# A change to a kernel

A Trainium2 kernel in raw Bass for eight cores. Each change is traced through the code before it is run; then its result is given, and at the end why.

## The inputs

From the reference program:

~~~python
D_MODEL = 2048
BATCH = 16
SEQ = 256
DEPTH = 1
DEC_BATCH = 2
DEC_SEQ = 1024
GRID_W = 64
N_DIR = 2
A_W = D_MODEL // 2
B_W = D_MODEL - A_W
DK_A = 128
DV_A = 128
H_A = A_W // DV_A
DV_B = 256
DK_B = DV_B // 2
H_B = B_W // DV_B
CONV_W = 3
CHUNK = 64
FFN = 4 * D_MODEL
EPS = 1e-6
SPLIT_SIZES = (3 * A_W, A_W, N_DIR * H_A, N_DIR * H_A,
               H_B * DK_B, H_B * DK_B, B_W, B_W, N_DIR * H_B, N_DIR * H_B)
PROJ_W = sum(SPLIT_SIZES)
def setup_inputs(seed: int = 0) -> dict:
    key = jax.random.key(seed)
    ks = jax.random.split(key, 32)
    nrm = jax.random.normal
    d = D_MODEL
    dt = jnp.exp(jax.random.uniform(ks[17], (DEPTH, N_DIR, H_A), minval=np.log(1e-3), maxval=np.log(1e-1)))
    return {
        'x_prompt': nrm(ks[0], (BATCH, SEQ, d), jnp.float32),
        'x_sample': nrm(ks[1], (DEC_BATCH, DEC_SEQ, d), jnp.float32),
        'state_delta': 0.05 * nrm(ks[2], (DEC_BATCH, DEPTH, N_DIR, H_A, DK_A, DV_A), jnp.float32),
        'state_mlstm_C': 0.1 * nrm(ks[3], (DEC_BATCH, DEPTH, N_DIR, H_B, DK_B, DV_B), jnp.float32),
        'state_mlstm_n': 0.1 * nrm(ks[4], (DEC_BATCH, DEPTH, N_DIR, H_B, DK_B), jnp.float32),
        'state_mlstm_m': 0.5 * nrm(ks[5], (DEC_BATCH, DEPTH, N_DIR, H_B), jnp.float32),
        'c': nrm(ks[6], (DEC_BATCH, d), jnp.float32),
        'c_ctx': nrm(ks[7], (d,), jnp.float32),
        'w_ada': 0.5 * d ** -0.5 * nrm(ks[8], (DEPTH, d, 6 * d), jnp.float32),
        'b_ada': 0.01 * nrm(ks[9], (DEPTH, 6 * d), jnp.float32),
        'norm_mix_pre': 1.0 + 0.05 * nrm(ks[10], (DEPTH, d), jnp.float32),
        'norm_mix_post': 1.0 + 0.05 * nrm(ks[11], (DEPTH, d), jnp.float32),
        'norm_ffn_pre': 1.0 + 0.05 * nrm(ks[12], (DEPTH, d), jnp.float32),
        'norm_ffn_post': 1.0 + 0.05 * nrm(ks[13], (DEPTH, d), jnp.float32),
        'w_in': d ** -0.5 * nrm(ks[14], (DEPTH, d, PROJ_W), jnp.float32),
        'conv_w': CONV_W ** -0.5 * nrm(ks[15], (DEPTH, 3 * A_W, CONV_W), jnp.float32),
        'a_log': jnp.log(jax.random.uniform(ks[16], (DEPTH, N_DIR, H_A), minval=1.0, maxval=16.0)),
        'dt_bias': dt + jnp.log(-jnp.expm1(-dt)),
        'norm_a': 1.0 + 0.05 * nrm(ks[18], (DEPTH, DV_A), jnp.float32),
        'mlstm_ibias': -1.0 + 0.1 * nrm(ks[19], (DEPTH, N_DIR, H_B), jnp.float32),
        'mlstm_fbias': jax.random.uniform(ks[20], (DEPTH, N_DIR, H_B), minval=3.0, maxval=6.0),
        'norm_b': 1.0 + 0.05 * nrm(ks[21], (DEPTH, DV_B), jnp.float32),
        'w_out': d ** -0.5 * nrm(ks[22], (DEPTH, d, d), jnp.float32),
        'w_ffn1': d ** -0.5 * nrm(ks[23], (DEPTH, d, FFN), jnp.float32),
        'w_ffn2': FFN ** -0.5 * nrm(ks[24], (DEPTH, FFN, d), jnp.float32),
    }
~~~

## The kernel

This version passes the check below. Parts that the changes do not touch are left out, as marked.

~~~python
import numpy as np
import concourse.bass as bass
import concourse.mybir as mybir
from concourse.bass_utils import run_bass_kernel_spmd
F32 = mybir.dt.float32
BF16 = mybir.dt.bfloat16
F32R = mybir.dt.float32r
AF = mybir.ActivationFunctionType
ALU = mybir.AluOpType
AX = mybir.AxisListType
D = 2048
KC = 16
NT = 1024
NTILE = 8
# ... lines 15 to 24 left out
P_COND, P_BADA, P_NRM, P_CW, P_NAB, P_FLG, P_GP, P_SM, P_MR, NPRM = 0, 16, 112, 176, 248, 251, 253, 301, 309, 312
def make_consts():
# ... lines 27 to 42 left out
    offs, o = {}, 0
    for n in CNAMES:
        offs[n] = (o, c[n].shape[1])
        o += c[n].shape[1]
    return np.ascontiguousarray(np.concatenate([c[n] for n in CNAMES], axis=1)), offs
def fill_of(it):
# ... lines 49 to 66 left out
    if it >= 9:
        g += [(3, 1 + 2 * j, 'f2', ('eb', it - 9, j)) for j in range(4)]
    return sorted(g, key=lambda x: x[0:2])
def count_fill():
    n = {'f0': 0, 'f1': 0, 'f2': 0}
# ... lines 72 to 74 left out
            pos[g] = n[b]
            bank[g] = b
            n[b] += 1
    return pos, bank
# ... lines 79 to 85 stand in the diff
            at = (8 * it + s, 7)
            if g[0] in col and g[2] == 0:
                w.append((('in', col[g[0]] + g[1]), at))
            elif g[0] == 'bq' and g[2] == 0:
                w.append((('in', 32 + g[1]), at))
            elif g[0] == 'bk' and g[2] == 0:
                w.append((('in', 36 + g[1]), at))
            elif g[0] in ('bv0', 'bv1') and g[2] == 0:
                w.append((('in', 40 + 2 * g[1] + int(g[0][2])), at))
            elif g[0] in ('bo0', 'bo1') and g[2] == 0:
                w.append((('in', 48 + 2 * g[1] + int(g[0][2])), at))
# ... lines 97 to 128 left out
def build():
    nc = bass.Bass("TRN2", target_bir_lowering=False)
    cat, offs = make_consts()
    NCF = cat.shape[1]
    def din(name, shape):
        return nc.dram_tensor(name, list(shape), F32, kind="ExternalInput").ap()
    def dout(name, shape):
        return nc.dram_tensor(name, list(shape), F32, kind="ExternalOutput").ap()
    xT = din("xT", [D, NT])
    prm = din("prm", [128, NPRM])
    cst = din("cst", [128, NCF])
# ... lines 140 to 143 left out
    w_gate = din("w_gate", [128, 16 * 48])
# ... lines 145 to 147 left out
    st_m = dout("st_m", [8, 4])
    scr_t = nc.dram_tensor("scr_fm", [32, NT], F32)
    scr = scr_t.ap()
    SEMS = {}
    def sem(name):
        if name not in SEMS:
            SEMS[name] = nc.alloc_semaphore(name=name)
        return SEMS[name]
    def sb(name, shape, dtype):
        return nc.alloc_sbuf_tensor(name, list(shape), dtype)
    scopes = []
    def sbs(name, shape, dtype):
        g = nc.sbuf_tensor(name, list(shape), dtype)
        h = g.__enter__()
        scopes[-1].append(g)
        return h
    def close_scope():
        for g in reversed(scopes.pop()):
            g.__exit__(None, None, None)
    CF = sb("cf", [128, NCF], F32)
    PR = sb("prmt", [128, NPRM], F32)
    ONESB = sb("onesb", [128, 128], BF16)
    IDB = sb("identb", [128, 128], BF16)
    EPSC = sb("epsc", [128, 2], F32)
    WB = [sb("wb%d" % i, [128, 16, 128], BF16) for i in range(NR)]
    yT = sb("yT", [128, KC, NT], BF16)
    modT = sb("modT", [128, 96], F32)
    a1 = sb("a1", [128, KC], F32)
# ... lines 176 to 178 left out
    sT = sb("sT", [128, KC], BF16)
    scopes.append([])
    hT = sbs("hT", [128, KC, NT], BF16)
# ... lines 182 to 184 left out
    EMF = sbs("emf", [128, 32], F32)
    negA = sbs("negA", [128, 16], F32)
    EG = sbs("eg", [128, NTILE, 2, 24], F32)
    DS = sbs("ds", [128, NTILE, 104], F32)
    OSS = sbs("oss", [128, NTILE], F32)
    JNK = sbs("jnk", [128, 2, 256], BF16)
    scopes.append([])
    X = sbs("x", [128, KC, NT], F32)
    SQX = [sbs("sqx%d" % i, [128, NT], BF16) for i in range(2)]
# ... lines 194 to 220 stand in the diff
    STG = [sbs("stg%d" % i, [128, 2, 128], F32) for i in range(2)]
    CIN = [sbs("cin%d" % i, [128, 2, 257], F32) for i in range(2)]
    scopes.append([])
    RAW = [sbs("raw%d" % i, [128, NT], F32) for i in range(2)]
    Y3 = [sbs("ycv%d" % i, [128, NT], F32) for i in range(3)]
    VSB = sbs("vsb", [128, NT], BF16)
# ... lines 227 to 232 stand in the diff
    WT = [sbs("wt%d" % i, [128, 2, 128], BF16) for i in range(2)]
    ATT = [sbs("att%d" % i, [128, 2, 128], BF16) for i in range(3)]
    QG = [sbs("qg%d" % i, [128, 2, 128], BF16) for i in range(3)]
    KD = [sbs("kd%d" % i, [128, 2, 128], BF16) for i in range(3)]
# ... lines 237 to 247 left out
    SD = [sbs("sd%d" % i, [128, 2, 128], F32) for i in range(2)]
# ... lines 249 to 293 left out
    PS = {n: nc.alloc_psum_tensor("ps_" + n, [128, 512], F32)
          for n in ('f0', 'f1', 'f2', 'k', 'i', 'j', 's0', 's1')}
    PSD = [PS['s0'], PS['s1']]
    PDC = [PS['i'], PS['j']]
    def cf(name):
        o, n = offs[name]
        return CF[:, o:o + n]
    def par(c0, n=1):
        return PR[:, c0:c0 + n]
    def wb(i):
        return WB[i % NR]
    def pcol(c0, c1, k):
        return PR[:, c0:c1].unsqueeze(1).to_broadcast([128, k, c1 - c0])
# ... lines 307 to 309 left out
        return t[:, ts[0]::ts[1] - ts[0], :] if ts[1] > ts[0] else t[:, ts[0]::ts[1] - ts[0], :][:, 0:2, :]
    def evacuated(e, g):
        e.wait_ge(sem(FBANK[g] + '_fr'), FPOS[g] + 1)
# ... lines 313 to 330 stand in the diff
        e.memset(EPSC[:, 1:2], 1.0).then_inc(sem('cons'), 1)
        for i in range(ADA1 + NR):
            if i >= NR:
# ... lines 334 to 341 stand in the diff
            if kc % 2 == 0:
                e.wait_ge(sem('sqa'), kc // 2 + 1)
            else:
                e.wait_ge(sem('sqd'), kc // 2 + 1)
            e.matmul(PS['i'][:], ONESB[:], SQX[kc % 2][:, 0:512], start=kc == 0, stop=kc == 15)
            e.matmul(PS['j'][:], ONESB[:], SQX[kc % 2][:, 512:1024], start=kc == 0, stop=kc == 15).then_inc(sem('nx'), 1)
        e.wait_ge(sem('st'), 1)
# ... lines 349 to 399 stand in the diff
        e.activation(sT[:], par(P_COND, 16), AF.Silu).then_inc(sem('st'), 1)
        for kc in range(0, 16, 2):
            if kc % 4 == 0:
                e.wait_ge(sem('x%d' % (kc // 4)), 16)
            if kc >= 2:
                e.wait_ge(sem('nx'), kc - 1)
            e.activation(SQX[0][:], X[:, kc, :], AF.Square).then_inc(sem('sqa'), 1)
        e.wait_ge(sem('nx'), 16)
        e.activation(RVX[:, 0:512], PS['i'][:], AF.Ln, scale=1.0 / D, bias=EPSC[:, 0:1]).then_inc(sem('lnx'), 1)
        e.activation(RVX[:, 512:1024], PS['j'][:], AF.Ln, scale=1.0 / D, bias=EPSC[:, 0:1]).then_inc(sem('lnx'), 1)
# ... lines 410 to 527 stand in the diff
        WAT.setdefault(WL[i - NR][1], []).append(i)
    FILL = {}
    for it in range(-1, 13):
# ... lines 531 to 537 stand in the diff
            if 0 <= m < NA:
                h, (t0, t1) = m // 8, tiles(m)
                if m >= 2:
                    e.wait_ge(sem('ga'), m - 1)
                    e.wait_ge(sem('geb'), m - 1)
                for d, t in ((0, t0), (1, t1)):
                    src = bass.AP(scr_t, (16 * d + 8 + h) * NT + t * 128, [[0, 128], [-8 * NT, 2], [1, 128]])
                    e.dma_start(BC[m % 2][:, d], src).then_inc(sem('bc%d' % (m % 2)), 16)
            if -4 <= n < 60 and n % 8 == 4:
                h = n // 8 + 1
                if h >= 2:
                    for d in range(2):
                        e.wait_ge(sem('sd%d' % d), 16 * (h - 2) + 2)
                e.dma_start(SD[h % 2][:], sdelta[:, h].rearrange("d p n -> p d n")).then_inc(sem('sdl%d' % (h % 2)), 16)
# ... lines 552 to 558 left out
            if 0 <= m < NA and m % 2 == 1:
                h, s, q = m // 8, m % 8, m // 2
                for d in range(2):
                    e.wait_ge(sem('sd%d' % d), 2 * m + 3)
# ... lines 563 to 570 left out
    def pool_mix(e):
        for n in SLOTS:
            it, s = n // 8, n % 8
            h = it + 1
            for u in range(8):
# ... lines 576 to 584 left out
                if 0 <= n < NA and u == 3:
# ... lines 586 to 592 left out
                    idb = cf('ident').unsqueeze(1).to_broadcast([128, 2, 128])
# ... lines 594 to 606 left out
                for i in WAT.get((n, u), []):
                    e.wait_ge(sem(WDONE[i - NR][0]), WDONE[i - NR][1])
                    key = WL[i][0]
                    e.dma_start(wb(i)[:].rearrange("p k n -> p (k n)"), wsrc[key[0]][key[1]]).then_inc(sem('w%d' % (i % NR)), 16)
    def pe_fill(e, n, u):
        it, s = n // 8, n % 8
        if it <= 10:
            for s0, u0, bank, g in fill_of(it):
# ... lines 615 to 629 left out
                elif kind == 'm':
# ... lines 631 to 644 left out
                    ins.then_inc(sem('w_done' if j < 7 else bank + '_ps'), 1)
        for g in FILL.get((n, u), []):
# ... lines 647 to 679 left out
            elif kind == 'btk':
# ... lines 681 to 683 left out
                for i in range(4):
                    t = 4 * half + i
                    ins = e.transpose(PS[bank][:, i * 128:i * 128 + 128], KBF[:, t * 128:t * 128 + 128], cf('ident'))
                ins.then_inc(sem(bank + '_ps'), 1)
            elif kind == 'btv':
                e.wait_ge(sem(bank + '_fr'), FPOS[g])
                evacuated(e, ('bv1', h, 0))
                evacuated(e, ('bv1', h, 1))
                pb = PS[bank][:].bitcast(BF16)
                for t in range(NTILE):
# ... lines 694 to 706 stand in the diff
                    if ci == 0:
                        e.wait_ge(sem('j_ev'), 7 * m + 7)
                    for d in range(2):
                        e.wait_ge(sem('sd%d' % d), c + 1)
                        e.matmul(PSD[d][:, 0:128], WT[m % 2][:, d, :], SAb[d][:], start=True, stop=True
                                 ).then_inc(sem('ws%d' % d), 1)
                if 0 <= m < NA and u % 4 == 2:
# ... lines 714 to 717 left out
                    for d in range(2):
                        po = slice(64 * (ci if d == 0 else 1 - ci), 64 * (ci if d == 0 else 1 - ci) + 64)
# ... lines 720 to 724 left out
                if NA <= m < NU and u % 4 == 1:
# ... lines 726 to 730 left out
                    for d in range(2):
                        ch = ci if d == 0 else 1 - ci
                        po, tk = slice(64 * ch, 64 * ch + 64), slice(ts[d] * 128, ts[d] * 128 + 128)
# ... lines 734 to 793 left out
                if NA <= m < NU and u == 1:
# ... lines 795 to 802 left out
                    for d in range(2):
                        tk = slice(ts[d] * 128, ts[d] * 128 + 128)
# ... lines 805 to 807 left out
    def act_mix(e):
        def evac_wait(g):
            e.wait_ge(sem(FBANK[g] + '_ps'), FPOS[g] + 1)
        for n in SLOTS:
            it, s = n // 8, n % 8
# ... lines 813 to 818 stand in the diff
                                 )._wait_ge(sem('i_mm'), 6 * m + k).then_inc(sem('i_ev'), 1)
                if 0 <= m < NA and k == 7:
                    if m >= 2:
                        for d in range(2):
                            e.wait_ge(sem('vn%d' % d), 2 * (m - 2) + 2)
                    e.activation(UU[m % 2][:], PS['i'][:, 0:256].rearrange("p (d n) -> p d n", d=2), AF.Copy
# ... lines 825 to 870 left out
                if NA <= m < NU and u % 4 == 3:
# ... lines 872 to 874 left out
                    for d in range(2):
                        ch = ci if d == 0 else 1 - ci
                        po = slice(64 * ch, 64 * ch + 64)
                        e.activation(HB[d][po, ts[d], :], PSD[d][po, 0:256], AF.Copy, scale=TM[d][po, 1:2]
                                     )._wait_ge(sem('tm%d' % d), c + 1).then_inc(sem('hb%d' % d), 1)
                if it <= 7 and u == 0 and 1 <= s <= 3 and h <= 7:
# ... lines 881 to 883 left out
                    e.activation(RAW[(3 * h + i) % 2][:, 512:1024], PS[FBANK[g]][:], AF.Copy).then_inc(sem(FBANK[g] + '_fr'), 1)
# ... lines 885 to 892 left out
                if it <= 7 and u == 4 and s <= 2 and h <= 7:
# ... lines 894 to 898 left out
                    e.activation(RAW[(3 * h + i) % 2][:, 0:512], PS[FBANK[g]][:], AF.Copy).then_inc(sem(FBANK[g] + '_fr'), 1)
# ... lines 900 to 911 left out
                for kind, i, at in (('nq', 0, ((4, 7), (5, 0))), ('nk', 1, ((5, 6), (5, 7)))):
                    for half in range(2):
                        if h <= 7 and (s, u) == at[half]:
# ... lines 915 to 922 left out
                            if half == 1:
                                evacuated(e, (kind, h, 0))
                                evacuated(e, (kind, h, 1))
                                e.activation(RVT[:], RVT[:], AF.Exp, scale=-0.5).then_inc(sem('rv'), 1)
# ... lines 927 to 940 left out
                if 1 <= it <= 8 and s == 2 and u == 5:
                    e.activation(OSS[:], OSS[:], AF.Ln, scale=1.0 / 128, bias=EPSC[:, 0:1])._wait_ge(sem('oss'), 10 * (it - 1) + 8
                                                                                                 ).then_inc(sem('oss'), 1)
                    e.activation(OSS[:], OSS[:], AF.Exp, scale=-0.5)._wait_ge(sem('oss'), 10 * (it - 1) + 9).then_inc(sem('oss'), 1)
                if 0 <= b <= 3:
                    if s == 1 and u == 2:
# ... lines 947 to 952 left out
                        e.activation(KBB[b % 2][:], KBF[:], AF.Copy).then_inc(sem('kbb'), 1)
                    for sl, kind in ((1, 'bv0'), (2, 'bv1'), (3, 'bq'), (4, 'bo0'), (5, 'bo1')):
# ... lines 955 to 960 left out
                        ps = PS[FBANK[g]]
                        if kind[0:2] == 'bv':
                            if b >= 1 and kind == 'bv0' and half == 0:
                                e.wait_ge(sem('f1_ps'), FPOS[('btv', b - 1, 1)] + 1)
                            e.activation(VBR[:, int(kind[2]), tk], ps[:], AF.Copy).then_inc(sem(FBANK[g] + '_fr'), 1)
                        elif kind == 'bq':
# ... lines 967 to 969 left out
                            e.activation(QB[b % 2][:, tk], ps[:], AF.Copy, scale=QSC).then_inc(sem(FBANK[g] + '_fr'), 1)
                        else:
                            if b >= 2 and kind == 'bo0' and half == 0:
                                e.wait_ge(sem('f2_fr'), FPOS[('eb', b - 2, 3)] + 1)
                            e.activation(OG[b % 2][:, int(kind[2]), tk], ps[:], AF.Exp, scale=-1.0).then_inc(sem(FBANK[g] + '_fr'), 1)
                    if s == 6 and u == 1:
                        og = OG[b % 2][:].rearrange("p j n -> p (j n)")
                        e.wait_ge(sem('f1_fr'), FPOS[('bo1', b, 1)] + 1)
                        e.activation(og, og, AF.Ln, bias=EPSC[:, 1:2]).then_inc(sem('og0'), 1)
                        e.activation(og, og, AF.Exp, scale=-1.0)._wait_ge(sem('og0'), b + 1).then_inc(sem('og'), 1)
                if 0 <= b - 1 <= 3 and s == 0 and u == 0:
# ... lines 981 to 983 left out
                    e.activation(VE[(b - 1) % 2][:, :, 128:256], src, AF.Copy).then_inc(sem(FBANK[g] + '_fr'), 1)
# ... lines 985 to 991 left out
                if it >= 9 and s == 2 and u == 5:
                    e.activation(OSS[:], OSS[:], AF.Ln, scale=1.0 / 256, bias=EPSC[:, 0:1])._wait_ge(sem('oss'), 10 * (it - 1) + 8
                                                                                                 ).then_inc(sem('oss'), 1)
                    e.activation(OSS[:], OSS[:], AF.Exp, scale=-0.5)._wait_ge(sem('oss'), 10 * (it - 1) + 9).then_inc(sem('oss'), 1)
# ... lines 996 to 1008 stand in the diff
                    q = m // 2
                    for d in range(2):
                        ch = ci if d == 0 else 1 - ci
                        po = slice(64 * ch, 64 * ch + 64)
                        if u % 4 == 1:
                            if ci == 0:
                                e.wait_ge(sem('i_ev'), 6 * m + 6)
                            e.tensor_tensor(VN[d][po, :], UU[m % 2][po, d, :], PSD[d][po, 0:128], ALU.subtract
# ... lines 1017 to 1036 left out
                        e.tensor_copy(OO[d][po, ts[d], :], PSD[d][po, 128:256]).then_inc(sem('sd%d' % d), 1)
# ... lines 1038 to 1043 left out
                if NA <= m < NU and u % 4 == 2:
                    c, bb, ts = 2 * (m - NA) + ci, m // 8 - 8, tiles(m)
                    q = (m - NA) // 2
                    for d in range(2):
                        ch = ci if d == 0 else 1 - ci
                        po = slice(64 * ch, 64 * ch + 64)
# ... lines 1050 to 1059 left out
                        e.reciprocal(TM[d][po, 1:2], TM[d][po, 0:1])._wait_ge(sem('tma%d' % d), 2 * c + 2).then_inc(sem('tm%d' % d), 1)
                        e.scalar_tensor_tensor(CN[d][:], CN[d][:], eg, PDC[d][:, 0:257], ALU.mult, ALU.add).then_inc(sem('cn%d' % d), 1)
                        if c % 4 == 3:
# ... lines 1063 to 1067 left out
                            if c % 16 < 15:
                                e.tensor_scalar(CNb[d][:, 0:257], CN[d][:], par(P_FLG), None, ALU.mult)
                                e.tensor_scalar(CN[d][:], CN[d][:], par(P_FLG), None, ALU.mult).then_inc(sem('cb%d' % d), 1)
# ... lines 1071 to 1083 left out
                if 0 <= m < NA and k <= 6:
                    e.wait_ge(sem('j_mm'), 7 * m + k)
                    ps = PS['j'][:].rearrange("p (a d n) -> p a d n", a=2, d=2)
# ... lines 1087 to 1100 left out
                if 0 <= n < NA:
                    p, hh, ts = n % 2, n // 8, tiles(n)
                    if u == 0:
# ... lines 1104 to 1108 left out
                        e.tensor_tensor(GE[p][:, :, 1:3, :], BC[p][:, :, 1, :].unsqueeze(2).to_broadcast([128, 2, 2, 128]),
                                        MASKS[:, :, 1:3, :], ALU.add).then_inc(sem('ga'), 1)
# ... lines 1111 to 1133 left out
                if h <= 7 and 1 <= s <= 3 and 1 <= u <= 3:
# ... lines 1135 to 1140 left out
                    if u == 1:
                        e.wait_ge(sem('ctr'), 3 * h + i + 1)
                        e.scalar_tensor_tensor(y3[:, :, 1:256], x3[:, :, 0:255], PR[:, P_CW + ci3:P_CW + ci3 + 1], y3[:, :, 1:256],
                                               ALU.mult, ALU.add).then_inc(sem('cv'), 1)
                    elif u == 2:
                        e.scalar_tensor_tensor(y3[:, :, 0:255], x3[:, :, 1:256], PR[:, P_CW + 48 + ci3:P_CW + 49 + ci3], y3[:, :, 0:255],
                                               ALU.mult, ALU.add)._wait_ge(sem('cv'), base + 1).then_inc(sem('cv'), 1)
                    else:
                        e.scalar_tensor_tensor(y4[:, :, 1:4, 0], x4[:, :, 0:3, 63], CWF[:, 0, ci3:ci3 + 1], y4[:, :, 1:4, 0],
                                               ALU.mult, ALU.add)._wait_ge(sem('cv'), base + 2).then_inc(sem('cv'), 1)
                        e.scalar_tensor_tensor(y4[:, :, 0:3, 63], x4[:, :, 1:4, 0], CWF[:, 1, ci3:ci3 + 1], y4[:, :, 0:3, 63],
                                               ALU.mult, ALU.add)._wait_ge(sem('cv'), base + 3).then_inc(sem('conv'), 1)
# ... lines 1153 to 1165 left out
                if (0 <= it <= 6 and s == 7 and u == 7) or (it == 8 and s == 0 and u == 0):
# ... lines 1167 to 1170 left out
                    e.tensor_tensor(modT[:, cl:cl + 8], PS[FBANK[g]][:, 0:8], par(P_BADA + cl, 8), ALU.add).then_inc(sem(FBANK[g] + '_fr'), 1)
# ... lines 1172 to 1257 left out
        e.wait_ge(sem('st_m'), 16)
# ... lines 1259 to 1295 left out
                        ins.then_inc(sem('w_done'), 1)
# ... lines 1297 to 1337 left out
                e.activation(RL[c % 2][:], PS[BK[j]][:], AF.Relu)._wait_ge(sem('w_done'), WDONE[last_block(('w1', c, hf))][1]
                                                                      ).then_inc(sem('e%d' % j), 1)
# ... lines 1340 to 1352 left out
                e.tensor_copy(MIX[:, c, :], PS[BK[j]][:])._wait_ge(sem('w_done'), WDONE[last_block(g)][1]).then_inc(sem('e%d' % j), 1)
# ... lines 1354 to 1371 left out
                e.tensor_copy(FT[:, c, :], PS[BK[j]][:])._wait_ge(sem('w_done'), WDONE[last_block(g)][1]).then_inc(sem('e%d' % j), 1)
# ... lines 1373 to 1459 left out
def kernel(**inputs):
# ... lines 1461 to 1470 left out
    sd = np.zeros((16, 1, 2, 8, 128, 128), f)
# ... lines 1472 to 1487 left out
~~~

## The check

Each version is built for the chip and then run in the instruction-level simulator with its race detector on. The run must end, and the outputs must be finite and agree with the reference within bounds. A version can fail by a data race, a semaphore race, a deadlock, NaN or inf, wrong values, a read of memory that it has not written, or a refusal by the build. The simulator fills memory that was never written with NaN and refuses most reads of bytes that still belong to an earlier tile.

## Change 1, to the kernel above

~~~diff
--- before.py
+++ after.py
@@ -79,7 +79,7 @@
 FPOS, FBANK = count_fill()
 ADA1 = 32
 def weight_order():
-    w = [(('ada', c), (-100, 0)) for c in range(ADA1)]
+    w = [(('ada', c), (-100, 0)) for g in range(4) for c in list(range(4 * g, 4 * g + 4)) + list(range(16 + 4 * g, 20 + 4 * g))]
     col = {'q': 0, 'k': 8, 'v': 16, 'g': 24}
     for it in range(-1, 11):
         for s, u, b, g in fill_of(it):
@@ -194,27 +194,6 @@
     RVX = sbs("rvx", [128, NT], F32)
     close_scope()
     scopes.append([])
-    TZ = sbs("tz", [128, NTILE, 40], F32)
-    TG = sbs("tg", [128, NTILE, 40], F32)
-    GX = sbs("gx", [128, NTILE, 64], F32)
-    LB = sbs("lb", [128, NTILE, 16], F32)
-    CS = sbs("cs", [128, NTILE, 24], F32)
-    TOT = sbs("tot", [128, NTILE, 2, 24], F32)
-    FMF = sbs("fmf", [16, NT], F32)
-    FMB = sbs("fmb", [16, NT], F32)
-    LFT = sbs("lft", [8, NT], F32)
-    LIT = sbs("lit", [8, NT], F32)
-    CUM = sbs("cum", [8, NT], F32)
-    VMX = sbs("vmx", [8, NT], F32)
-    ONE8 = sbs("one8", [8, 256], F32)
-    MX4 = sbs("mx4", [8, 4], F32)
-    MF = sbs("mf", [8, 4], F32)
-    EMS = sbs("ems", [8, 4], F32)
-    XD = sbs("xd", [8, 8, 4], F32)
-    sbs("behind_x", [128, 11 * 1024], F32)
-    GW = sbs("gw", [128, KC, 48], BF16)
-    close_scope()
-    scopes.append([])
     GR = [sbs("graw%d" % i, [128, NT], BF16) for i in range(3)]
     OO = [sbs("oo%d" % i, [128, NTILE, 128], F32) for i in range(2)]
     OS = sbs("osum", [128, NTILE, 128], F32)
@@ -227,6 +206,27 @@
     SQ = sbs("sqb", [128, NT], BF16)
     RVT = sbs("rvt", [128, NT], F32)
     sbs("gap", [128, 64], F32)
+    scopes.append([])
+    TZ = sbs("tz", [128, NTILE, 40], F32)
+    TG = sbs("tg", [128, NTILE, 40], F32)
+    GL = sbs("gl", [128, NTILE, 24], F32)
+    LI = sbs("li", [128, NTILE, 8], F32)
+    LBT = sbs("lbt", [128, NTILE, 2, 8], F32)
+    CS = sbs("cs", [128, NTILE, 24], F32)
+    TOT = sbs("tot", [128, NTILE, 2, 24], F32)
+    TRX = sbs("trx", [128, NTILE, 72], F32)
+    FM = sbs("fm", [32, NT], F32)
+    LFT = sbs("lft", [8, NT], F32)
+    LIT = sbs("lit", [8, NT], F32)
+    CUM = sbs("cum", [8, NT], F32)
+    VMX = sbs("vmx", [8, NT], F32)
+    ONE8 = sbs("one8", [8, 256], F32)
+    MX4 = sbs("mx4", [8, 4], F32)
+    MF = sbs("mf", [8, 4], F32)
+    EMS = sbs("ems", [8, 4], F32)
+    XD = sbs("xd", [8, 8, 4], F32)
+    GW = sbs("gw", [128, KC, 48], BF16)
+    close_scope()
     SA = [sbs("sa%d" % d, [128, 128], F32) for d in range(2)]
     SAb = [sbs("sab%d" % d, [128, 128], BF16) for d in range(2)]
     UU = [sbs("uu%d" % i, [128, 2, 128], F32) for i in range(2)]
@@ -313,18 +313,13 @@
     MO = [offs['maskf'][0], offs['maskb'][0]]
     MASKS = CF[:, MO[0]:MO[0] + 768].rearrange("p (d m n) -> p d m n", d=2, m=3)
     GPS = PS['s0'][:, 0:384].rearrange("p (t n) -> p t n", t=8)
+    ADAB = ['k', 's0', 's1', 'f2']
     def sp_first(e):
         e.dma_start(PR[:], prm).then_inc(sem('prm'), 16)
-        e.dma_start(CF[:], cst).then_inc(sem('cst'), 16)
         for q in range(4):
             e.dma_start(X[:, 4 * q:4 * q + 4, :], xT[512 * q:512 * q + 512, :].rearrange("(k p) n -> p k n", p=128)
                         ).then_inc(sem('x%d' % q), 16)
-        e.wait_ge(sem('fm_d'), 1)
-        e.dma_start(scr[0:16, :], FMF[:]).then_inc(sem('scr'), 16)
-        e.wait_ge(sem('fm_a'), 1)
-        e.dma_start(scr[16:32, :], FMB[:]).then_inc(sem('scr'), 16)
-        e.wait_ge(sem('mf'), 1)
-        e.dma_start(st_m, MF[:]).then_inc(sem('st_m'), 16)
+        e.dma_start(CF[:], cst).then_inc(sem('cst'), 16)
     def pool_first(e):
         e.memset(ONESB[:], 1.0)
         e.memset(EPSC[:, 0:1], EPS)
@@ -334,8 +329,9 @@
                 e.wait_ge(sem(WDONE[i - NR][0]), WDONE[i - NR][1])
             (kind, c), at = WL[i]
             e.dma_start(wb(i)[:].rearrange("p k n -> p (k n)"), wsrc[kind][c]).then_inc(sem('w%d' % (i % NR)), 16)
-        e.wait_ge(sem('ht'), 16)
-        e.dma_start(GW[:].rearrange("p k n -> p (k n)"), w_gate).then_inc(sem('gw'), 16)
+            if i == 24:
+                e.wait_ge(sem('ht0'), 1)
+                e.dma_start(GW[:].rearrange("p k n -> p (k n)"), w_gate).then_inc(sem('gw'), 16)
     def pe_first(e):
         e.wait_ge(sem('cons'), 1)
         for kc in range(16):
@@ -349,51 +345,16 @@
         for i in range(ADA1):
             e.wait_ge(sem('w%d' % (i % NR)), 16 * (i // NR + 1))
             for kc in range(16):
-                ins = e.matmul(PS['k'][:, i:i + 1], wb(i)[:, kc, :], sT[:, kc:kc + 1], start=kc == 0, stop=kc == 15)
+                ins = e.matmul(PS[ADAB[i // 8]][:, i % 8:i % 8 + 1], wb(i)[:, kc, :], sT[:, kc:kc + 1], start=kc == 0, stop=kc == 15)
             ins.then_inc(sem('w_done'), 1)
         e.wait_ge(sem('gw'), 16)
-        e.wait_ge(sem('ht'), 16)
+        e.wait_ge(sem('hta'), 8)
+        e.wait_ge(sem('htd'), 8)
         for t in range(NTILE):
             for kc in range(16):
                 ins = e.matmul(PS['s0'][:, t * 48:t * 48 + 48], hT[:, kc, t * 128:t * 128 + 128], GW[:, kc, :],
                                start=kc == 0, stop=kc == 15)
         ins.then_inc(sem('gp'), 1)
-        e.wait_ge(sem('gx'), 1)
-        e.wait_ge(sem('mod1'), 1)
-        for t in range(NTILE):
-            o = t * 24
-            e.matmul(PS['s1'][:, o:o + 8], cf('trif'), GX[:, t, 0:8], start=True, stop=True)
-            e.matmul(PS['s1'][:, o + 8:o + 16], cf('trib'), GX[:, t, 32:40], start=True, stop=True)
-            e.matmul(PS['s1'][:, o + 16:o + 20], cf('trif'), LB[:, t, 0:4], start=True, stop=True)
-            e.matmul(PS['s1'][:, o + 20:o + 24], cf('trib'), LB[:, t, 4:8], start=True, stop=True)
-            for c, on in enumerate(('onesl', 'onesr')):
-                o = t * 48 + c * 24
-                e.matmul(PS['k'][:, o:o + 8], cf(on), GX[:, t, 0:8], start=True, stop=True)
-                e.matmul(PS['k'][:, o + 8:o + 16], cf(on), GX[:, t, 32:40], start=True, stop=True)
-                ins = e.matmul(PS['k'][:, o + 16:o + 24], cf(on), LB[:, t, 0:8], start=True, stop=True)
-        ins.then_inc(sem('g_ct'), 1)
-        e.wait_ge(sem('lnx'), 2)
-        for t in range(NTILE):
-            o = t % 4 * 128
-            pf = PS['i' if t < 4 else 'j']
-            e.matmul(pf[0:16, o:o + 128], GX[:, t, 0:16], cf('trif'), start=True, stop=False)
-            e.matmul(pf[0:16, o:o + 128], GX[:, t, 16:32], cf('ident'), start=False, stop=True)
-            pf = PS['f0' if t < 4 else 'f1']
-            e.matmul(pf[0:16, o:o + 128], GX[:, t, 32:48], cf('trib'), start=True, stop=False)
-            ins = e.matmul(pf[0:16, o:o + 128], GX[:, t, 48:64], cf('ident'), start=False, stop=True)
-        ins.then_inc(sem('g_fm'), 1)
-        for t in range(NTILE):
-            o = t % 4 * 128
-            ins = e.matmul(PS['s0' if t < 4 else 'f2'][0:8, o:o + 128], LB[:, t, 0:8], cf('ident'), start=True, stop=True)
-        ins.then_inc(sem('g_lf'), 1)
-        e.wait_ge(sem('fm_d'), 1)
-        for t in range(NTILE):
-            o = t % 4 * 128
-            ins = e.matmul(PS['i' if t < 4 else 'j'][0:8, o:o + 128], LB[:, t, 8:16], cf('ident'), start=True, stop=True)
-        ins.then_inc(sem('g_li'), 1)
-        e.wait_ge(sem('xd'), 1)
-        e.matmul(PS['k'][:, 0:32], ONE8[:, 0:128], XD[:].rearrange("r a s -> r (a s)"), start=True, stop=True
-                 ).then_inc(sem('g_em'), 1)
     def act_first(e):
         e.wait_ge(sem('prm'), 16)
         e.wait_ge(sem('cons'), 1)
@@ -410,118 +371,168 @@
         e.activation(RVX[:], RVX[:], AF.Exp, scale=-0.5)._wait_ge(sem('lnx'), 2).then_inc(sem('rvx'), 1)
         e.activation(negA[:], par(P_GP, 16), AF.Exp).then_inc(sem('nega'), 1)
         e.activation(EM0[:], par(P_SM, 8), AF.Exp).then_inc(sem('em0'), 1)
-        e.wait_ge(sem('mod1'), 1)
-        for kc in range(16):
-            e.activation(hT[:, kc, :], X[:, kc, :], AF.Identity, scale=a1[:, kc:kc + 1], bias=modT[:, kc:kc + 1]
-                         )._wait_ge(sem('xn'), kc + 1).then_inc(sem('ht'), 1)
-        e.activation(TG[:], TZ[:], AF.Abs)._wait_ge(sem('tz'), 1).then_inc(sem('tg'), 1)
-        e.activation(TG[:], TG[:], AF.Exp, scale=-1.0)._wait_ge(sem('tg'), 1).then_inc(sem('tg'), 1)
-        e.activation(TG[:], TG[:], AF.Ln, bias=EPSC[:, 1:2])._wait_ge(sem('tg'), 2).then_inc(sem('tg'), 1)
-        e.wait_ge(sem('g_fm'), 1)
-        e.activation(FMB[:, 0:512], PS['f0'][0:16, :], AF.Copy)
-        e.activation(FMB[:, 512:1024], PS['f1'][0:16, :], AF.Copy).then_inc(sem('fm_a'), 1)
-        e.wait_ge(sem('cs'), 1)
-        e.activation(EG[:].rearrange("p t c n -> p (t c n)"), TOT[:].rearrange("p t c n -> p (t c n)"), AF.Exp)
-        e.activation(DS[:, :, 32:40], GX[:, :, 24:32], AF.Exp)
-        e.activation(DS[:, :, 40:48], GX[:, :, 56:64], AF.Exp)
-        e.activation(DS[:, :, 88:96], CS[:, :, 16:24], AF.Exp, scale=-1.0)
-        e.wait_ge(sem('ds'), 1)
-        e.activation(DS[:, :, 48:64], DS[:, :, 16:32], AF.Exp)
-        e.activation(DS[:, :, 64:88], DS[:, :, 64:88], AF.Exp)
-        e.activation(DS[:, :, 96:104], DS[:, :, 96:104], AF.Exp).then_inc(sem('dse'), 1)
-        e.wait_ge(sem('mf'), 1)
-        e.activation(EMS[:], MF[:], AF.Exp, scale=-1.0).then_inc(sem('ems'), 1)
+        for g in range(4):
+            e.wait_ge(sem('mod1'), g + 1)
+            for kc in (4 * g, 4 * g + 2):
+                e.wait_ge(sem('xn'), kc + 1)
+                e.activation(hT[:, kc, :], X[:, kc, :], AF.Identity, scale=a1[:, kc:kc + 1], bias=modT[:, kc:kc + 1]
+                             ).then_inc(sem('hta'), 1)
     def dve_first(e):
         e.wait_ge(sem('prm'), 16)
         e.tensor_scalar(NFL[:], par(P_FLG), -1.0, None, ALU.mult).then_inc(sem('nfl'), 1)
         e.tensor_scalar(CWF[:, 0, :], par(P_CW, 24), NFL[:, 0:1], None, ALU.mult)._wait_ge(sem('nfl'), 1)
         e.tensor_scalar(CWF[:, 1, :], par(P_CW + 48, 24), NFL[:, 0:1], None, ALU.mult)
-        e.wait_ge(sem('cst'), 16)
-        e.tensor_copy(IDB[:], cf('ident')).then_inc(sem('idb'), 1)
         for kc in range(1, 16, 2):
             if kc % 4 == 1:
                 e.wait_ge(sem('x%d' % (kc // 4)), 16)
             if kc >= 2:
                 e.wait_ge(sem('nx'), kc - 1)
             e.tensor_tensor(SQX[1][:], X[:, kc, :], X[:, kc, :], ALU.mult).then_inc(sem('sqd'), 1)
+        e.wait_ge(sem('cst'), 16)
+        e.tensor_copy(IDB[:], cf('ident')).then_inc(sem('idb'), 1)
+        e.wait_ge(sem('nega'), 1)
+        e.tensor_scalar(negA[:], negA[:], -1.0, None, ALU.mult).then_inc(sem('nega2'), 1)
         e.wait_ge(sem('rvx'), 1)
         for kc in range(16):
-            e.tensor_tensor(X[:, kc, :], X[:, kc, :], RVX[:], ALU.mult).then_inc(sem('xn'), 1)
-        e.wait_ge(sem('w_done'), ADA1)
-        e.tensor_tensor(modT[:, 0:32], PS['k'][:, 0:32], par(P_BADA, 32), ALU.add).then_inc(sem('mod0'), 1)
-        e.scalar_tensor_tensor(a1[:], modT[:, 16:32], 1.0, par(P_NRM, 16), ALU.add, ALU.mult
-                               )._wait_ge(sem('mod0'), 1).then_inc(sem('mod1'), 1)
-        e.wait_ge(sem('nega'), 1)
-        e.tensor_scalar(negA[:], negA[:], -1.0, None, ALU.mult).then_inc(sem('nega2'), 1)
-        e.wait_ge(sem('ht'), 16)
-        e.memset(GX[:], 0.0).then_inc(sem('gx0'), 1)
-        e.memset(ONE8[:], 1.0).then_inc(sem('one8'), 1)
-        e.wait_ge(sem('gp'), 1)
-        e.tensor_tensor(TZ[:, :, 0:16], GPS[:, :, 0:16], pcol(P_GP + 16, P_GP + 32, 8), ALU.add)
-        e.tensor_scalar(TZ[:, :, 16:32], GPS[:, :, 16:32], -1.0, None, ALU.mult)
-        e.tensor_tensor(LB[:, :, 8:16], GPS[:, :, 32:40], pcol(P_GP + 32, P_GP + 40, 8), ALU.add)
-        e.scalar_tensor_tensor(TZ[:, :, 32:40], GPS[:, :, 40:48], -1.0, pcol(P_GP + 40, P_GP + 48, 8),
-                               ALU.mult, ALU.subtract).then_inc(sem('tz'), 1)
-        e.wait_ge(sem('tg'), 3)
-        e.scalar_tensor_tensor(TG[:], TZ[:], 0.0, TG[:], ALU.max, ALU.add)._wait_ge(sem('tz'), 1).then_inc(sem('sp'), 1)
-        e.wait_ge(sem('gx0'), 1)
-        e.wait_ge(sem('nega2'), 1)
-        e.wait_ge(sem('sp'), 1)
-        nf = negA[:, 0:8].unsqueeze(1).to_broadcast([128, 8, 8])
-        nb = negA[:, 8:16].unsqueeze(1).to_broadcast([128, 8, 8])
-        for o in (0, 8):
-            e.tensor_tensor(GX[:, :, o:o + 8], TG[:, :, 0:8], nf, ALU.mult)
-            e.tensor_tensor(GX[:, :, 32 + o:40 + o], TG[:, :, 8:16], nb, ALU.mult)
-        e.tensor_scalar(GX[:, :, 24:32], TG[:, :, 16:24], -1.0, None, ALU.mult)
-        e.tensor_scalar(GX[:, :, 56:64], TG[:, :, 24:32], -1.0, None, ALU.mult)
-        e.tensor_scalar(LB[:, :, 0:8], TG[:, :, 32:40], -1.0, None, ALU.mult).then_inc(sem('gx'), 1)
-        e.wait_ge(sem('g_ct'), 1)
-        e.tensor_copy(CS[:].rearrange("p t n -> p (t n)"), PS['s1'][:, 0:192])
-        e.tensor_copy(TOT[:].rearrange("p t c n -> p (t c n)"), PS['k'][:, 0:384]).then_inc(sem('cs'), 1)
-        e.wait_ge(sem('cs'), 1)
-        e.tensor_scalar(DS[:, :, 0:16], CS[:, :, 0:16], -1.0, None, ALU.mult)
-        e.wait_ge(sem('gx'), 1)
-        e.tensor_tensor(DS[:, :, 16:24], CS[:, :, 0:8], GX[:, :, 24:32], ALU.add)
-        e.tensor_tensor(DS[:, :, 24:32], CS[:, :, 8:16], GX[:, :, 56:64], ALU.add)
-        e.tensor_tensor(DS[:, :, 80:88], LB[:, :, 8:16], CS[:, :, 16:24], ALU.subtract).then_inc(sem('ds0'), 1)
-        e.wait_ge(sem('ds0'), 1)
-        for c in range(2):
-            po = slice(64 * c, 64 * c + 64)
-            e.tensor_tensor(DS[po, :, 64:80], TOT[po, :, c, 0:16], CS[po, :, 0:16], ALU.subtract)
-            ins = e.tensor_tensor(DS[po, :, 96:104], DS[po, :, 80:88], TOT[po, :, c, 16:24], ALU.add)
-        ins.then_inc(sem('ds'), 1)
-        e.wait_ge(sem('g_fm'), 1)
-        e.tensor_copy(FMF[:, 0:512], PS['i'][0:16, :])
-        e.tensor_copy(FMF[:, 512:1024], PS['j'][0:16, :]).then_inc(sem('fm_d'), 1)
-        e.wait_ge(sem('g_lf'), 1)
-        e.tensor_copy(LFT[:, 0:512], PS['s0'][0:8, :])
-        e.tensor_copy(LFT[:, 512:1024], PS['f2'][0:8, :]).then_inc(sem('lft'), 1)
-        e.wait_ge(sem('g_li'), 1)
-        e.tensor_copy(LIT[:, 0:512], PS['i'][0:8, :])
-        e.tensor_copy(LIT[:, 512:1024], PS['j'][0:8, :]).then_inc(sem('lit'), 1)
-        e.wait_ge(sem('lft'), 1)
-        e.wait_ge(sem('one8'), 1)
-        for q in range(4):
-            k = slice(256 * q, 256 * q + 256)
-            ins = e.tensor_tensor_scan(CUM[:, k], ONE8[:], LFT[:, k], 0.0, ALU.mult, ALU.add)
-        ins.then_inc(sem('cum'), 1)
-        e.wait_ge(sem('lit'), 1)
-        e.wait_ge(sem('cum'), 1)
-        e.scalar_tensor_tensor(VMX[:], CUM[:], PR[0:8, P_MR:P_MR + 1], LIT[:], ALU.mult, ALU.add).then_inc(sem('vmx'), 1)
-        e.scalar_tensor_tensor(VMX[:], LFT[:], PR[0:8, P_MR + 1:P_MR + 2], VMX[:], ALU.mult, ALU.add
-                               )._wait_ge(sem('vmx'), 1).then_inc(sem('vmx'), 1)
-        e.tensor_reduce(MX4[:], VMX[:].rearrange("r (s t) -> r s t", s=4), AX.X, ALU.max
-                        )._wait_ge(sem('vmx'), 2).then_inc(sem('vmx'), 1)
-        e.wait_ge(sem('vmx'), 3)
-        e.scalar_tensor_tensor(MF[:], CUM[:, 255::256], PR[0:8, P_MR + 2:P_MR + 3], MX4[:], ALU.mult, ALU.add
-                               ).then_inc(sem('vmx'), 1)
-        e.tensor_tensor(MF[:], MF[:], CUM[:, 255::256], ALU.max)._wait_ge(sem('vmx'), 4).then_inc(sem('mf'), 1)
-        e.wait_ge(sem('ems'), 1)
-        for q in range(4):
-            ins = e.tensor_scalar(XD[:, :, q], CF[0:8, offs['ident'][0]:offs['ident'][0] + 8], EMS[:, q:q + 1], None, ALU.mult)
-        ins.then_inc(sem('xd'), 1)
-        e.wait_ge(sem('g_em'), 1)
-        e.tensor_copy(EMF[:], PS['k'][:, 0:32]).then_inc(sem('emf'), 1)
+            ins = e.tensor_tensor(X[:, kc, :], X[:, kc, :], RVX[:], ALU.mult).then_inc(sem('xn'), 1)
+        for g in range(4):
+            q, ps = 4 * g, PS[ADAB[g]]
+            e.wait_ge(sem('w_done'), 8 * g + 8)
+            e.tensor_tensor(modT[:, q:q + 4], ps[:, 0:4], par(P_BADA + q, 4), ALU.add)
+            e.tensor_tensor(modT[:, 16 + q:20 + q], ps[:, 4:8], par(P_BADA + 16 + q, 4), ALU.add).then_inc(sem('mod0'), 1)
+            e.scalar_tensor_tensor(a1[:, q:q + 4], modT[:, 16 + q:20 + q], 1.0, par(P_NRM + q, 4), ALU.add, ALU.mult
+                                   )._wait_ge(sem('mod0'), g + 1).then_inc(sem('mod1'), 1)
+            e.wait_ge(sem('mod1'), g + 1)
+            e.wait_ge(sem('xn'), 16)
+            for kc in (q + 1, q + 3):
+                e.tensor_scalar(hT[:, kc, :], X[:, kc, :], a1[:, kc:kc + 1], modT[:, kc:kc + 1], ALU.mult, ALU.add
+                                ).then_inc(sem('htd'), 1)
+    def sp_gates(e):
+        e.wait_ge(sem('fm'), 2)
+        e.dma_start(scr, FM[:]).then_inc(sem('scr'), 16)
+        e.wait_ge(sem('mf'), 1)
+        e.dma_start(st_m, MF[:]).then_inc(sem('st_m'), 16)
+    def pe_gates(e, n, u):
+        if (n, u) == (-8, 5):
+            e.wait_ge(sem('gx'), 1)
+            e.wait_ge(sem('cst'), 16)
+            gl = GL[:].rearrange("p t n -> p (t n)")
+            e.matmul(PS['s1'][:, 0:192], cf('trif'), gl, start=True, stop=True)
+            e.matmul(PS['s1'][:, 192:384], cf('trib'), gl, start=True, stop=True)
+            e.matmul(PS['k'][:, 0:192], cf('onesl'), gl, start=True, stop=True)
+            e.matmul(PS['k'][:, 192:384], cf('onesr'), gl, start=True, stop=True).then_inc(sem('g_ct'), 1)
+        if (n, u) == (-7, 1):
+            e.wait_ge(sem('trx'), 1)
+            e.wait_ge(sem('lnx'), 2)
+            for t in range(NTILE):
+                o = t % 4 * 128
+                ins = e.transpose(PS['i' if t < 4 else 'j'][0:72, o:o + 128], TRX[:, t, :], cf('ident'))
+            ins.then_inc(sem('g_tr'), 1)
+        if (n, u) == (-5, 0):
+            e.wait_ge(sem('xd'), 1)
+            e.matmul(PS['k'][:, 0:32], ONE8[:, 0:128], XD[:].rearrange("r a s -> r (a s)"), start=True, stop=True
+                     ).then_inc(sem('g_em'), 1)
+    def act_gates(e, n, u):
+        if (n, u) == (-8, 1):
+            e.activation(TG[:], TZ[:], AF.Abs)._wait_ge(sem('tz'), 1).then_inc(sem('tg'), 1)
+            e.activation(TG[:], TG[:], AF.Exp, scale=-1.0)._wait_ge(sem('tg'), 1).then_inc(sem('tg'), 1)
+            e.activation(TG[:], TG[:], AF.Ln, bias=EPSC[:, 1:2])._wait_ge(sem('tg'), 2).then_inc(sem('tg'), 1)
+        if (n, u) == (-7, 2):
+            e.wait_ge(sem('g_tr'), 1)
+            e.activation(FM[:, 0:512], PS['i'][0:32, :], AF.Copy).then_inc(sem('fm'), 1)
+            e.activation(FM[:, 512:1024], PS['j'][0:32, :], AF.Copy).then_inc(sem('fm'), 1)
+            e.wait_ge(sem('ds'), 1)
+            e.activation(EG[:].rearrange("p t c n -> p (t c n)"), TOT[:].rearrange("p t c n -> p (t c n)"), AF.Exp)
+            e.activation(DS[:, :, 32:48], LBT[:].rearrange("p t d n -> p t (d n)"), AF.Exp)
+            e.activation(DS[:, :, 88:96], CS[:, :, 16:24], AF.Exp, scale=-1.0)
+            e.activation(DS[:, :, 48:64], DS[:, :, 16:32], AF.Exp)
+            e.activation(DS[:, :, 64:88], DS[:, :, 64:88], AF.Exp)
+            e.activation(DS[:, :, 96:104], DS[:, :, 96:104], AF.Exp).then_inc(sem('dse'), 1)
+        if (n, u) == (-6, 2):
+            e.wait_ge(sem('mf'), 1)
+            e.activation(EMS[:], MF[:], AF.Exp, scale=-1.0).then_inc(sem('ems'), 1)
+    def dve_gates(e, n, u):
+        if (n, u) == (-8, 0):
+            e.memset(TRX[:], 0.0).then_inc(sem('trx0'), 1)
+            e.memset(ONE8[:], 1.0).then_inc(sem('one8'), 1)
+            e.wait_ge(sem('gp'), 1)
+            e.tensor_tensor(TZ[:, :, 0:16], GPS[:, :, 0:16], pcol(P_GP + 16, P_GP + 32, 8), ALU.add)
+            e.tensor_scalar(TZ[:, :, 16:32], GPS[:, :, 16:32], -1.0, None, ALU.mult)
+            e.tensor_tensor(LI[:], GPS[:, :, 32:40], pcol(P_GP + 32, P_GP + 40, 8), ALU.add).then_inc(sem('li'), 1)
+            e.scalar_tensor_tensor(TZ[:, :, 32:40], GPS[:, :, 40:48], -1.0, pcol(P_GP + 40, P_GP + 48, 8),
+                                   ALU.mult, ALU.subtract).then_inc(sem('tz'), 1)
+        if (n, u) == (-8, 3):
+            e.wait_ge(sem('tg'), 3)
+            e.scalar_tensor_tensor(TG[:], TZ[:], 0.0, TG[:], ALU.max, ALU.add)._wait_ge(sem('tz'), 1).then_inc(sem('sp'), 1)
+            e.wait_ge(sem('nega2'), 1)
+            e.wait_ge(sem('sp'), 1)
+            e.tensor_tensor(GL[:, :, 0:16], TG[:, :, 0:16], negA[:].unsqueeze(1).to_broadcast([128, 8, 16]), ALU.mult)
+            e.tensor_scalar(GL[:, :, 16:24], TG[:, :, 32:40], -1.0, None, ALU.mult).then_inc(sem('gx'), 1)
+            e.tensor_scalar(LBT[:].rearrange("p t d n -> p t (d n)"), TG[:, :, 16:32], -1.0, None, ALU.mult).then_inc(sem('gx'), 1)
+        if (n, u) == (-8, 6):
+            e.wait_ge(sem('g_ct'), 1)
+            fw = PS['s1'][:, 0:192].rearrange("p (t n) -> p t n", t=8)
+            bw = PS['s1'][:, 192:384].rearrange("p (t n) -> p t n", t=8)
+            e.tensor_copy(CS[:, :, 0:8], fw[:, :, 0:8])
+            e.tensor_copy(CS[:, :, 8:16], bw[:, :, 8:16])
+            e.tensor_copy(CS[:, :, 16:20], fw[:, :, 16:20])
+            e.tensor_copy(CS[:, :, 20:24], bw[:, :, 20:24]).then_inc(sem('cs'), 1)
+            for c in range(2):
+                ins = e.tensor_copy(TOT[:, :, c, :], PS['k'][:, 192 * c:192 * c + 192].rearrange("p (t n) -> p t n", t=8))
+            ins.then_inc(sem('cs'), 1)
+            tr4 = TRX[:, :, 0:32].rearrange("p t (d a n) -> p t d a n", d=2, a=2)
+            cs3 = CS[:, :, 0:16].rearrange("p t (d n) -> p t d n", d=2)
+            e.wait_ge(sem('trx0'), 1)
+            e.wait_ge(sem('gx'), 2)
+            e.tensor_copy(TRX[:, :, 32:40], GL[:, :, 16:24])
+            e.wait_ge(sem('li'), 1)
+            e.tensor_copy(TRX[:, :, 64:72], LI[:])
+            e.wait_ge(sem('cs'), 1)
+            e.tensor_copy(tr4[:, :, :, 0, :], cs3)
+            e.tensor_tensor(tr4[:, :, :, 1, :], cs3, LBT[:], ALU.add).then_inc(sem('trx'), 1)
+            e.tensor_scalar(DS[:, :, 0:16], CS[:, :, 0:16], -1.0, None, ALU.mult)
+            e.tensor_tensor(DS[:, :, 16:32], CS[:, :, 0:16], LBT[:].rearrange("p t d n -> p t (d n)"), ALU.add)
+            e.tensor_tensor(DS[:, :, 80:88], LI[:], CS[:, :, 16:24], ALU.subtract).then_inc(sem('ds0'), 1)
+            e.wait_ge(sem('ds0'), 1)
+            e.wait_ge(sem('cs'), 2)
+            for c in range(2):
+                po = slice(64 * c, 64 * c + 64)
+                e.tensor_tensor(DS[po, :, 64:80], TOT[po, :, c, 0:16], CS[po, :, 0:16], ALU.subtract)
+                ins = e.tensor_tensor(DS[po, :, 96:104], DS[po, :, 80:88], TOT[po, :, c, 16:24], ALU.add)
+            ins.then_inc(sem('ds'), 1)
+        if (n, u) == (-7, 4):
+            e.wait_ge(sem('g_tr'), 1)
+            for q in range(2):
+                k = slice(512 * q, 512 * q + 512)
+                e.tensor_copy(LFT[:, k], PS['ij'[q]][32:40, :])
+                ins = e.tensor_copy(LIT[:, k], PS['ij'[q]][64:72, :])
+            ins.then_inc(sem('lit'), 1)
+            e.wait_ge(sem('lit'), 1)
+            e.wait_ge(sem('one8'), 1)
+            for q in range(4):
+                k = slice(256 * q, 256 * q + 256)
+                ins = e.tensor_tensor_scan(CUM[:, k], ONE8[:], LFT[:, k], 0.0, ALU.mult, ALU.add)
+            ins.then_inc(sem('cum'), 1)
+        if (n, u) == (-7, 7):
+            e.wait_ge(sem('cum'), 1)
+            e.scalar_tensor_tensor(VMX[:], CUM[:], PR[0:8, P_MR:P_MR + 1], LIT[:], ALU.mult, ALU.add).then_inc(sem('vmx'), 1)
+            e.scalar_tensor_tensor(VMX[:], LFT[:], PR[0:8, P_MR + 1:P_MR + 2], VMX[:], ALU.mult, ALU.add
+                                   )._wait_ge(sem('vmx'), 1).then_inc(sem('vmx'), 1)
+        if (n, u) == (-6, 0):
+            e.tensor_reduce(MX4[:], VMX[:].rearrange("r (s t) -> r s t", s=4), AX.X, ALU.max
+                            )._wait_ge(sem('vmx'), 2).then_inc(sem('vmx'), 1)
+            e.wait_ge(sem('vmx'), 3)
+            e.scalar_tensor_tensor(MF[:], CUM[:, 255::256], PR[0:8, P_MR + 2:P_MR + 3], MX4[:], ALU.mult, ALU.add
+                                   ).then_inc(sem('vmx'), 1)
+            e.tensor_tensor(MF[:], MF[:], CUM[:, 255::256], ALU.max)._wait_ge(sem('vmx'), 4).then_inc(sem('mf'), 1)
+        if (n, u) == (-6, 4):
+            e.wait_ge(sem('ems'), 1)
+            for q in range(4):
+                ins = e.tensor_scalar(XD[:, :, q], CF[0:8, offs['ident'][0]:offs['ident'][0] + 8], EMS[:, q:q + 1], None, ALU.mult)
+            ins.then_inc(sem('xd'), 1)
+        if (n, u) == (-5, 4):
+            e.wait_ge(sem('g_em'), 1)
+            e.tensor_copy(EMF[:], PS['k'][:, 0:32]).then_inc(sem('emf'), 1)
     SLOTS = range(-8, 102)
     WAT = {}
     for i in range(ADA1 + NR, len(WL)):
@@ -531,7 +542,8 @@
         for s, u, b, g in fill_of(it):
             FILL.setdefault((8 * it + s, u), []).append(g)
     def sp_mix(e):
-        e.wait_ge(sem('scr'), 32)
+        sp_gates(e)
+        e.wait_ge(sem('scr'), 16)
         e.wait_ge(sem('dse'), 1)
         for n in SLOTS:
             m = n + 1
@@ -694,13 +706,16 @@
                     ins = e.transpose(pb[:, t * 128:t * 128 + 128], VBR[:, half, t * 128:t * 128 + 128], IDB[:])
                 ins.then_inc(sem(bank + '_ps'), 1)
     def pe_mix(e):
-        e.wait_ge(sem('emf'), 1)
         e.wait_ge(sem('idb'), 1)
-        e.wait_ge(sem('dse'), 1)
-        e.wait_ge(sem('scr'), 32)
-        e.wait_ge(sem('st_m'), 16)
+        e.wait_ge(sem('mod1'), 4)
         for n in SLOTS:
+            if n == -2:
+                e.wait_ge(sem('emf'), 1)
+                e.wait_ge(sem('dse'), 1)
+                e.wait_ge(sem('scr'), 16)
+                e.wait_ge(sem('st_m'), 16)
             for u in range(8):
+                pe_gates(e, n, u)
                 m, ci = n - 2, u // 4
                 if 0 <= m < NA and u % 4 == 0:
                     c = 2 * m + ci
@@ -813,6 +828,7 @@
             h = it + 1
             b = it - 7
             for u in range(8):
+                act_gates(e, n, u)
                 m, k = n - 1, u + 1
                 if 0 <= m < NA and k <= 5:
                     e.activation(CHQ[k % 2][:].bitcast(F32R), PS['i'][:, 0:256].rearrange("p (d n) -> p d n", d=2), AF.Copy
@@ -996,13 +1012,15 @@
     def dve_mix(e):
         def evac_wait(g):
             e.wait_ge(sem(FBANK[g] + '_ps'), FPOS[g] + 1)
-        e.wait_ge(sem('sdl0'), 16)
-        for d in range(2):
-            e.tensor_copy(SAb[d][:], SD[0][:, d, :]).then_inc(sem('sd%d' % d), 1)
         for n in SLOTS:
             it, s = n // 8, n % 8
             h, b = it + 1, it - 7
             for u in range(8):
+                dve_gates(e, n, u)
+                if (n, u) == (0, 0):
+                    e.wait_ge(sem('sdl0'), 16)
+                    for d in range(2):
+                        e.tensor_copy(SAb[d][:], SD[0][:, d, :]).then_inc(sem('sd%d' % d), 1)
                 m, ci = n - 2, u // 4
                 if 0 <= m < NA and u % 4 in (1, 3):
                     c, hh, ts = 2 * m + ci, m // 8, tiles(m)
~~~

### Trace

1. The diff, hunk by hunk.
   - `weight_order`: the 32 'ada' blocks come in groups of eight, 4g..4g+3 and then 16+4g..19+4g.
   - Scopes: the gate scope after X, with `behind_x`, goes. A new scope after `gap` holds TZ, TG, GL, LI, LBT, CS, TOT, TRX, FM, LFT..XD and GW. GX, LB, FMF and FMB go.
   - `ADAB` names banks k, s0, s1, f2. In `sp_first` the CF load moves behind the X loads, and the scr and st_m stores leave.
   - `pool_first`: the GW load moves inside the loop at `i == 24`, behind `ht0`.
   - `pe_first`: ada outputs go to `PS[ADAB[i // 8]]`, the gate matmuls wait on `hta` and `htd`, and the rest leaves.
   - `act_first`, `dve_first`: hT is split, even kc on ScalarE (`hta`), odd kc on VectorE (`htd`), with `mod0`/`mod1` counted per group.
   - New `sp_gates`, `pe_gates`, `act_gates`, `dve_gates`, with semaphores fm, trx, trx0, g_tr, li and others.
   - `sp_mix`, `pe_mix`, `act_mix`, `dve_mix`: calls to the gate functions, waits moved to n == -2, and the SAb seed moved to (0, 0).

2. Weight order. With g = 0 the order is 0,1,2,3,16,17,18,19. With g = 3 it is 12..15, 28..31. Matmul i writes column `i % 8` of bank `i // 8`, so columns 0:4 hold chunks q..q+3 and 4:8 hold 16+q..19+q. VectorE reads `ps[:, 0:4]` into `modT[:, q:q + 4]` and `ps[:, 4:8]` into `modT[:, 16 + q:20 + q]`, which agrees. Whether the rest of `weight_order` sorts on more than the position is in omitted lines.

3. Ada banks. Does VectorE read a bank while TensorE writes it? Group g is read after `e.wait_ge(sem('w_done'), 8 * g + 8)`. TensorE then writes the next bank, k, s0, s1, f2 in turn. The gate matmul reuses s0 only after `htd` reaches 8, and VectorE's reads of every ada bank precede its last `htd`. This closes.

4. hT counts. ScalarE does kc = 4g and 4g+2: four groups of two give `hta` = 8. VectorE does q+1 and q+3: `htd` = 8. Both match the waits in `pe_first`. `modT` and `a1` are covered by `mod1` = g+1, because VectorE's writes to `modT` lie before the `a1` instruction, which waits on `mod0`.

5. `pool_first`, traced. The loop is `for i in range(ADA1 + NR)`, with ADA1 = 32, so i = 24 is reached whatever NR is. For i = 0..23 it loads weights, waiting on WDONE of block i-NR once the ring is full. At i = 24 it issues that weight DMA and then runs:
   `e.wait_ge(sem('ht0'), 1)`
   Which instruction increments `ht0`? `sem(name)` allocates any name on first use, so a name without a producer is no Python error.

6. The search for a producer. In `act_first` the hT write ends in `.then_inc(sem('hta'), 1)`. In `dve_first` it ends in `.then_inc(sem('htd'), 1)`. The removed code incremented `ht`, not `ht0`. `sp_first` increments prm, x0..x3 and cst. `pe_first` increments nx, w_done and gp. The remaining `act_first` names are st, sqa, lnx, rvx, nega and em0; the remaining `dve_first` names are nfl, sqd, idb, nega2, xn, mod0 and mod1. None of the gate functions increments `ht0`. The five first-stage functions are printed from end to end, between the context lines and the hunks, so no omitted line is inside them.

7. Could an omitted line in the mix or the FFN stage raise `ht0`? It would have to run while GpSimd stands at i = 24. Blocks 0..24 have been issued.
   - TensorE runs ada 0..24, giving `w_done` = 25 at most, and then stops at the wait for `w%d` of block 25, because that load stands behind the `ht0` wait in GpSimd's program order.
   - VectorE finishes groups 0, 1 and 2 (`w_done` 8, 16, 24). At g = 3 it waits for 32 and stops.
   - ScalarE finishes groups 0..2 and stops at `e.wait_ge(sem('mod1'), 4)`.
   - SP finishes `sp_first`, enters `sp_mix`, calls `sp_gates` and stops at `e.wait_ge(sem('fm'), 2)`. `fm` comes from ScalarE in the mix, which is behind its own stop.
   - GpSimd itself is in the wait.

   So no later code on any engine can run first. A producer hidden in a later stage would come too late and would leave the cycle as it is.

8. Does a smaller NR change this? GpSimd's slot wait at i needs WDONE of block i-NR, which TensorE supplies while weights arrive. For i up to 24 those are early ada blocks and are met. The loop therefore does arrive at i = 24 and stops there.

9. Gate chain, briefly. `GL` is complete at `gx` = 1, since the GL[:, :, 16:24] write carries the first increment and follows the 0:16 write on VectorE. `LBT` carries the second, and VectorE waits for `gx` 2 before reading it. `TRX` is zeroed (`trx0`), then its columns 0:32, 32:40 and 64:72 are filled before `trx`. Columns 40:64 remain 0, so the transposes read only written bytes.

10. Transposed banks i and j. ScalarE reads partitions 0:32 while VectorE reads 32:40 and 64:72 of the same bank, and nothing orders the two. The Trainium skill's PSUM page puts collisions at bank × 32-partition quadrant, and says different quadrants of one bank run clean. Quadrant 0 against 1 and 2 closes it. The next writers of i and j are beyond n == -2, where `pe_mix` waits on `emf` and `dse`; these follow both readers.

11. SBUF reuse. The gate scope overlays SA, UU, WT and what follows them. The (0, 0) placement of the SAb seed keeps that write behind `emf` on VectorE in program order, after the last gate read there. `sp_mix` waits on `scr` 16 and `dse` before its loads. Whether SD or others overlay ONE8 or XD depends on omitted sizes. These places come after the stop in any case.

12. Weighing. The certain fault is the `ht0` wait in `pool_first`: it has no increment in any code that can run before it, and blocks 25..31 of the ada weights are behind it. TensorE, VectorE, ScalarE and SP each end at a wait that depends on those loads. It does not depend on timing, and it comes before any gate code or overlay. The forecast is a run that never ends.

Verdict before the run: it deadlocks (chance of passing: 3 in 100).

### Result

The version deadlocked.

~~~text
DeadlockException: Deadlock detected!
simulate(): machine quiescent with 5 timeline(s) still parked — deadlock:
  Core 0: PL is stuck at I-9462 (EventSemaphore, just before kernel.py:334): ht0 (Sem245) is 0 and must be >= 1. Nothing found on this core adds to it.
  Core 0: PE is stuck at I-11578 (EventSemaphore, just before kernel.py:348): w0 (Sem240) is 80 and must be >= 96. PL I-9465 (DMACopy, kernel.py:331) would add 16, but comes 3 instructions after I-9462, where PL is stuck; 82 more instructions would add to it.
  Core 0: SP is stuck at I-52 (EventSemaphore, just before kernel.py:412): fm (Sem106) is 0 and must be >= 2. ACT I-664 (Activation, kernel.py:442) would add 1, but comes 15 instructions after I-649, where ACT is stuck; 1 more instruction would add to it.
  Core 0: DVE is stuck at I-3887 (EventSemaphore, just before kernel.py:401): w_done (Sem196) is 25 and must be >= 32. PE I-11594 (Matmult, kernel.py:348) would add 1, but comes 16 instructions after I-11578, where PE is stuck; 350 more instructions would add to it.
  Core 0: ACT is stuck at I-649 (EventSemaphore, just before kernel.py:378): mod1 (Sem140) is 3 and must be >= 4. DVE I-3890 (TensorScalarPtr, kernel.py:403) would add 1, but comes 3 instructions after I-3887, where DVE is stuck.
~~~

## Why change 1 failed

Another version passed the same check. Against the failing version:

~~~diff
--- before.py
+++ after.py
@@ -225,6 +225,7 @@
     MF = sbs("mf", [8, 4], F32)
     EMS = sbs("ems", [8, 4], F32)
     XD = sbs("xd", [8, 8, 4], F32)
+    sbs("behind_x", [128, 1280], F32)
     GW = sbs("gw", [128, KC, 48], BF16)
     close_scope()
     SA = [sbs("sa%d" % d, [128, 128], F32) for d in range(2)]
@@ -330,7 +331,6 @@
             (kind, c), at = WL[i]
             e.dma_start(wb(i)[:].rearrange("p k n -> p (k n)"), wsrc[kind][c]).then_inc(sem('w%d' % (i % NR)), 16)
             if i == 24:
-                e.wait_ge(sem('ht0'), 1)
                 e.dma_start(GW[:].rearrange("p k n -> p (k n)"), w_gate).then_inc(sem('gw'), 16)
     def pe_first(e):
         e.wait_ge(sem('cons'), 1)
@@ -453,6 +453,8 @@
             e.activation(EMS[:], MF[:], AF.Exp, scale=-1.0).then_inc(sem('ems'), 1)
     def dve_gates(e, n, u):
         if (n, u) == (-8, 0):
+            e.wait_ge(sem('hta'), 8)
+            e.wait_ge(sem('htd'), 8)
             e.memset(TRX[:], 0.0).then_inc(sem('trx0'), 1)
             e.memset(ONE8[:], 1.0).then_inc(sem('one8'), 1)
             e.wait_ge(sem('gp'), 1)
~~~

`pool_first` issues the load of block 24 and then runs `e.wait_ge(sem('ht0'), 1)`. No printed line increments `ht0`: the hT writes now end in `hta` and `htd`, and the removed code used `ht`. The message agrees: `ht0` is 0 and "Nothing found on this core adds to it."

The loads of blocks 25 to 31 stand behind that wait. PE has done 25 blocks (0 to 24) and waits for the next load: `w0` is 80, needs 96, and PL I-9465 comes 3 instructions after I-9462. DVE has finished groups 0 to 2 and needs `w_done` 32, with 25 present. ACT needs `mod1` 4 and has 3. SP needs `fm` 2, which ACT raises later. The rule, a wait with no producer never ends, comes from the code and the message.

The repair deletes the wait, which cures the deadlock. `behind_x` (1280 × 4 = 5120 bytes per partition) moves GW on; addresses are not printed. So the cure is real and not a silenced check.

By the code a chip would hang at the same semaphore. The Trainium skill's page on debugging hangs lists unsatisfiable semaphore waits as a cause. Not run there.

The trace in hindsight. The forecast was right, for the true cause. Steps 5 to 7 decided it. Recounted: `w_done` 25, three finished groups and SP parked on `fm` all match the message. 

Step 11 is incomplete: it names SA, UU and WT under the gate scope but not X, whose scope closes earlier. The memsets of TRX and ONE8 run before the `gp` wait, and the old `ht` wait of 16 before the gate memset is gone. ScalarE may still be reading X there: a likely second fault, not run in this version. Steps 2, 10 and 11 lean partly on left-out lines (sorting, later bank writers, sizes). The result settles only the `ht0` doubt.

To carry over. When a completion semaphore is split or renamed, match every remaining wait on that name with a printed increment that can run before it. If such a wait also guarded reused memory, find what now orders the new write behind the old readers.
